# Final FFN group spread over eight PSUM banks, final norm shared by three engines, gate recurrences split over two blocks

A Trainium2 kernel in raw Bass, reviewed for correctness before it was run.

## The reference

~~~python
import jax, jax.numpy as jnp
from jax import lax
import numpy as np
D_MODEL = 1024
BATCH = 1
SEQ = 1024
DEPTH = 1
CHUNK = 64
D_MIX = D_MODEL
ATT_HEADS = 8
ATT_KV_HEADS = 2
ATT_GROUP = ATT_HEADS // ATT_KV_HEADS
ATT_HEAD_DIM = 64
WINDOW = 128
WINDOW_CHUNKS = WINDOW // CHUNK
ML_HEADS = 4
ML_QK_DIM = 64
ML_V_DIM = 128
ML_CONV = 4
ML_F_BIAS_LO = 3.0
ML_F_BIAS_HI = 6.0
FFN_DIM = 2816
FFN_CONV = 3
EPS = 1e-6
ATT_Q_W = ATT_HEADS * ATT_HEAD_DIM
ATT_KV_W = ATT_KV_HEADS * ATT_HEAD_DIM
ML_QK_W = ML_HEADS * ML_QK_DIM
ML_V_W = ML_HEADS * ML_V_DIM
SPLIT_WIDTHS = (ATT_Q_W, ATT_KV_W, ATT_KV_W, ML_QK_W, ML_QK_W, ML_V_W, ML_V_W, ML_HEADS, ML_HEADS)
IN_W = ATT_Q_W + 2 * ATT_KV_W + 2 * ML_QK_W + 2 * ML_V_W + 2 * ML_HEADS
F_GATE_OFF = IN_W - ML_HEADS
kernel_name = 'hymba_swa_sink_mlstm_convffn'
def rmsnorm(x, g):
    x32 = x.astype(jnp.float32)
    y = x32 * lax.rsqrt(jnp.mean(x32 * x32, axis=-1, keepdims=True) + EPS)
    return (y * g.astype(jnp.float32)).astype(x.dtype)
def causal_dwconv(x, w, b):
    k = w.shape[0]
    s = x.shape[1]
    xp = jnp.pad(x, ((0, 0), (k - 1, 0), (0, 0)))
    out = b
    for j in range(k):
        out = out + xp[:, j:j + s, :] * w[j]
    return out
def shift_chunks(t, j):
    if j == 0:
        return t
    pad = [(0, 0), (j, 0)] + [(0, 0)] * (t.ndim - 2)
    return jnp.pad(t, pad)[:, :t.shape[1]]
def window_sink_attention(q, k, v, sinks):
    b, s, _ = q.shape
    nc = s // CHUNK
    q = q.reshape(b, nc, CHUNK, ATT_KV_HEADS, ATT_GROUP, ATT_HEAD_DIM)
    k = k.reshape(b, nc, CHUNK, ATT_KV_HEADS, ATT_HEAD_DIM)
    v = v.reshape(b, nc, CHUNK, ATT_KV_HEADS, ATT_HEAD_DIM)
    shifts = range(WINDOW_CHUNKS - 1, -1, -1)
    k_band = jnp.concatenate([shift_chunks(k, j) for j in shifts], axis=2)
    v_band = jnp.concatenate([shift_chunks(v, j) for j in shifts], axis=2)
    key_shift = np.repeat(np.arange(WINDOW_CHUNKS - 1, -1, -1), CHUNK)
    valid = jnp.arange(nc)[:, None] >= key_shift[None, :]
    scores = jnp.einsum('bnqkgd,bnskd->bnkgqs', q, k_band).astype(jnp.float32) * (ATT_HEAD_DIM ** -0.5)
    scores = jnp.where(valid[None, :, None, None, None, :], scores, -jnp.inf)
    sink = sinks.astype(jnp.float32).reshape(1, 1, ATT_KV_HEADS, ATT_GROUP, 1)
    lse = jnp.logaddexp(jax.nn.logsumexp(scores, axis=-1), sink)
    probs = jnp.exp(scores - lse[..., None]).astype(v.dtype)
    out = jnp.einsum('bnkgqs,bnskd->bnqkgd', probs, v_band)
    return out.reshape(b, s, ATT_Q_W)
def mlstm_chunkwise(q, k, v, i_pre, f_pre):
    b, s, _ = q.shape
    nc = s // CHUNK
    def heads(t, d):
        return t.astype(jnp.float32).reshape(b, nc, CHUNK, ML_HEADS, d).transpose(0, 3, 1, 2, 4)
    def gate(t):
        return t.astype(jnp.float32).reshape(b, nc, CHUNK, ML_HEADS).transpose(0, 3, 1, 2)
    q = heads(q, ML_QK_DIM)
    k = heads(k, ML_QK_DIM) * (ML_QK_DIM ** -0.5)
    v = heads(v, ML_V_DIM)
    log_i = gate(i_pre)
    log_f = jax.nn.log_sigmoid(gate(f_pre))
    cum_f = jnp.cumsum(log_f, axis=-1)
    tot_f = cum_f[..., -1]
    g = tot_f[..., None] - cum_f + log_i
    m_loc = jnp.max(g, axis=-1)
    w = jnp.exp(g - m_loc[..., None])
    c_loc = jnp.einsum('bhnl,bhnlk,bhnlv->bhnkv', w, k, v)
    n_loc = jnp.einsum('bhnl,bhnlk->bhnk', w, k)
    def step(carry, xs):
        c_st, n_st, m_st = carry
        c_l, n_l, m_l, f_l = xs
        m_new = jnp.maximum(f_l + m_st, m_l)
        a = jnp.exp(f_l + m_st - m_new)
        e = jnp.exp(m_l - m_new)
        c_new = a[..., None, None] * c_st + e[..., None, None] * c_l
        n_new = a[..., None] * n_st + e[..., None] * n_l
        return (c_new, n_new, m_new), (c_st, n_st, m_st)
    init = (jnp.zeros((b, ML_HEADS, ML_QK_DIM, ML_V_DIM), jnp.float32),
            jnp.zeros((b, ML_HEADS, ML_QK_DIM), jnp.float32),
            jnp.zeros((b, ML_HEADS), jnp.float32))
    xs = tuple(jnp.moveaxis(t, 2, 0) for t in (c_loc, n_loc, m_loc, tot_f))
    _, (c_prev, n_prev, m_prev) = lax.scan(step, init, xs)
    c_prev = jnp.moveaxis(c_prev, 0, 2)
    n_prev = jnp.moveaxis(n_prev, 0, 2)
    m_prev = jnp.moveaxis(m_prev, 0, 2)
    tri = jnp.tril(jnp.ones((CHUNK, CHUNK), dtype=bool))
    d = cum_f[..., :, None] - cum_f[..., None, :] + log_i[..., None, :]
    d = jnp.where(tri, d, -jnp.inf)
    m_t = jnp.maximum(cum_f + m_prev[..., None], jnp.max(d, axis=-1))
    s_qk = jnp.einsum('bhntk,bhnsk->bhnts', q, k) * jnp.exp(d - m_t[..., None])
    w_inter = jnp.exp(cum_f + m_prev[..., None] - m_t)
    num = (jnp.einsum('bhnts,bhnsv->bhntv', s_qk, v)
           + w_inter[..., None] * jnp.einsum('bhntk,bhnkv->bhntv', q, c_prev))
    den = jnp.sum(s_qk, axis=-1) + w_inter * jnp.einsum('bhntk,bhnk->bhnt', q, n_prev)
    h = num / jnp.maximum(jnp.abs(den), jnp.exp(-m_t))[..., None]
    return h.transpose(0, 2, 3, 1, 4).reshape(b, s, ML_V_W)
def hybrid_mixer(h, w_in, b_in, w_qk_conv, b_qk_conv, sinks, g_att, g_ml, w_out):
    z = h @ w_in + b_in
    idx = [int(i) for i in np.cumsum(SPLIT_WIDTHS)[:-1]]
    aq, ak, av, mq, mk, mv, mo, mi, mf = jnp.split(z, idx, axis=-1)
    mqk = jax.nn.silu(causal_dwconv(jnp.concatenate([mq, mk], axis=-1), w_qk_conv, b_qk_conv))
    mq, mk = jnp.split(mqk, 2, axis=-1)
    att = window_sink_attention(aq, ak, av, sinks)
    ml = mlstm_chunkwise(mq, mk, mv, mi, mf)
    ml = (jax.nn.sigmoid(mo.astype(jnp.float32)) * ml).astype(h.dtype)
    b, s, _ = h.shape
    att = rmsnorm(att, g_att)
    ml = rmsnorm(ml.reshape(b, s, ML_HEADS, ML_V_DIM), g_ml.reshape(ML_HEADS, ML_V_DIM)).reshape(b, s, ML_V_W)
    return jnp.concatenate([att, ml], axis=-1) @ w_out
def conv_ffn(h, w_up, w_conv, b_conv, w_down):
    u = causal_dwconv(h @ w_up, w_conv, b_conv)
    gate, up = jnp.split(u, 2, axis=-1)
    return (jax.nn.silu(gate) * up) @ w_down
def setup_inputs(seed: int = 0) -> dict:
    key = jax.random.key(seed)
    ks = jax.random.split(key, 16)
    f32 = jnp.float32
    def nrm(k, shape, scale):
        return jax.random.normal(k, shape, f32) * scale
    b_in = nrm(ks[3], (DEPTH, IN_W), 0.02)
    b_in = b_in.at[:, F_GATE_OFF:].add(jnp.linspace(ML_F_BIAS_LO, ML_F_BIAS_HI, ML_HEADS, dtype=f32))
    return {
        'x': nrm(ks[0], (BATCH, SEQ, D_MODEL), 1.0),
        'norm1_g': 1.0 + nrm(ks[1], (DEPTH, D_MODEL), 0.02),
        'w_in': nrm(ks[2], (DEPTH, D_MODEL, IN_W), D_MODEL ** -0.5),
        'b_in': b_in,
        'w_qk_conv': nrm(ks[4], (DEPTH, ML_CONV, 2 * ML_QK_W), ML_CONV ** -0.5),
        'b_qk_conv': nrm(ks[5], (DEPTH, 2 * ML_QK_W), 0.02),
        'attn_sinks': nrm(ks[6], (DEPTH, ATT_HEADS), 0.5),
        'g_att_out': 1.0 + nrm(ks[7], (DEPTH, ATT_Q_W), 0.02),
        'g_ml_out': 1.0 + nrm(ks[8], (DEPTH, ML_V_W), 0.02),
        'w_out': nrm(ks[9], (DEPTH, D_MIX, D_MODEL), D_MIX ** -0.5),
        'norm2_g': 1.0 + nrm(ks[10], (DEPTH, D_MODEL), 0.02),
        'w_up': nrm(ks[11], (DEPTH, D_MODEL, 2 * FFN_DIM), D_MODEL ** -0.5),
        'w_ffn_conv': nrm(ks[12], (DEPTH, FFN_CONV, 2 * FFN_DIM), FFN_CONV ** -0.5),
        'b_ffn_conv': nrm(ks[13], (DEPTH, 2 * FFN_DIM), 0.02),
        'w_down': nrm(ks[14], (DEPTH, FFN_DIM, D_MODEL), FFN_DIM ** -0.5),
        'final_g': 1.0 + nrm(ks[15], (D_MODEL,), 0.02),
    }
def reference(x, norm1_g, w_in, b_in, w_qk_conv, b_qk_conv, attn_sinks, g_att_out, g_ml_out,
              w_out, norm2_g, w_up, w_ffn_conv, b_ffn_conv, w_down, final_g):
    for l in range(DEPTH):
        h = rmsnorm(x, norm1_g[l])
        x = x + hybrid_mixer(h, w_in[l], b_in[l], w_qk_conv[l], b_qk_conv[l], attn_sinks[l],
                             g_att_out[l], g_ml_out[l], w_out[l])
        h = rmsnorm(x, norm2_g[l])
        x = x + conv_ffn(h, w_up[l], w_ffn_conv[l], b_ffn_conv[l], w_down[l])
    return rmsnorm(x, final_g)
_drawn_inputs = setup_inputs
def setup_inputs(seed=0):
    import zlib
    import numpy as np
    out = dict(_drawn_inputs(seed))
    spreads = {}
    factors = {'b_qk_conv': 4.654,
     'attn_sinks': 8.0,
     'g_att_out': 5.317,
     'g_ml_out': 5.47,
     'norm2_g': 5.164,
     'b_ffn_conv': 5.125,
     'final_g': 2.866}
    for name, (base, spread) in spreads.items():
        noise = np.random.default_rng([zlib.crc32(name.encode()), seed]).standard_normal(out[name].shape)
        drawn = base * np.exp(spread * noise) if base else spread * noise
        out[name] = __import__('jax').numpy.asarray(drawn.astype(out[name].dtype))
    for name, factor in factors.items():
        out[name] = (out[name] * factor).astype(out[name].dtype)
    return out
~~~

## The kernel before

This version passed the check below.

Parts that the change does not touch are left out, as marked.

~~~python
from contextlib import ExitStack
import concourse.bass as bass
from concourse import mybir
ALU = mybir.AluOpType
ACT = mybir.ActivationFunctionType
AX_X = mybir.AxisListType.X
F32 = mybir.dt.float32
F32R = mybir.dt.float32r
P = 128
D = 1024
S = 1024
NK = D // P
NT = S // P
HALF = 512
CHUNK = 64
NC = S // CHUNK
EPS = 1e-6
ATT_HEADS = 8
KV_HEADS = 2
HD = 64
ML_HEADS = 4
ML_QK = 64
ML_V = 128
ATT_SCALE = HD ** -0.5
ML_SCALE = ML_QK ** -0.5
ML_TAPS = 4
F = 2816
FT = F // P
FFN_TAPS = 3
PAIRS = 2
GROUPS = FT // PAIRS
AQ, AK, AV, MQ, MK, MV, MO = 0, 4, 5, 6, 8, 10, 14
ZT = 18
GATES = ZT * P
VEC_ROWS = {}
# ... lines 36 to 40 left out
VEC_A = _n
VEC_B = 2 * 2 * FT
VEC_C = 2 * FT
VECS = VEC_A + VEC_B + VEC_C
ROW_LOGF, ROW_CUM, ROW_CUM0, ROW_G, ROW_RESET, ROW_MAX, ROW_PREV, ROW_INTER, ROW_M, ROW_NEGMAX = range(1, 11)
SLOT = 4096
SLOTS = 51
NORM_TILES = 6
START = [("x", 0), ("x", 1), ("x", 2), ("w", 0), ("x", 3), ("h", 0), ("h", 1), ("h", 2), ("x", 4), ("h", 3),
         ("h", 4), ("h", 5), ("x", 5), ("h", 6), ("h", 7), ("w", 1), ("x", 6), ("x", 7)]\
    + [("h", _n) for _n in range(NK, 2 * NK)]
ATT_BLOCK = 8
# ... lines 53 to 56 left out
RAW_COUNT = {}
# ... lines 58 to 61 left out
WO_COUNT = {}
# ... lines 63 to 66 left out
def hymba_kernel(nc, x, norm1_g, w_in, b_in, w_qk_conv, b_qk_conv, attn_sinks, g_att_out, g_ml_out,
# ... lines 68 to 74 left out
    negmax_d = nc.dram_tensor("negmax_rows", (ML_HEADS, S), F32, kind="Internal").ap()
    inter_d = nc.dram_tensor("inter_rows", (ML_HEADS, S), F32, kind="Internal").ap()
    with ExitStack() as ctx:
        def sb(name, shape, dt=F32):
            return ctx.enter_context(nc.sbuf_tensor(name, shape, dt))
        def sem(name):
            return ctx.enter_context(nc.semaphore(name))
# ... lines 82 to 173 left out
        pz = [ctx.enter_context(nc.psum_tensor(f"pz{s}", [P, 2 * HALF], F32)) for s in range(2)]
        pd = [ctx.enter_context(nc.psum_tensor(f"pd{s}", [P, HALF], F32)) for s in range(4)]
        bank = [pz[0][:, 0:HALF], pz[0][:, HALF:], pz[1][:, 0:HALF], pz[1][:, HALF:]] + [p[:, :] for p in pd]
        names = """vec_loaded gain_loaded gain_turned gain_ready small_loaded gate_w_loaded const_made mem_made vec_turned vec_ready
# ... lines 178 to 183 left out
            att_scored att_topped att_exped att_summed att_scaled att_v_turned att_v_made
            att_p_turned att_p_made att_done att_kept att_squared dve_step
            ml_scored ml_k_turned ml_v_turned ml_o_turned ml_summed ml_stated
            ml_gate_made ml_v_made ml_k_made ml_p_made ml_state_made ml_den ml_inv ml_divided ml_kept ml_squared ml_ones
            att_folded norm_rooted norm_made
            mix_scaled mix_turned mix_hi_made mix_lo_made out_done x1_added x1_squared x1_mean x1_rooted
            x1_rstd x1_scaled h2_turned h2_f_made h2_hi_made h2_lo_made
            ffn_hi_made ffn_split up_done conv_first conv_tap conv_made silu_made prod_made
            act_hi_made act_split down_done down_added final_g_loaded
            x2_squared x2_mean x2_rooted x2_rstd y_made y_stored""".split()
        s = {n: sem(n) for n in names}
        x_loaded = [sem(f"x_loaded{i}") for i in range(NT)]
        x_reloaded = [sem(f"x_reloaded{i}") for i in range(2)]
        raw_loaded = [sem(f"raw_loaded{i}") for i in range(2)]
        wo_loaded = [sem(f"wo_loaded{i}") for i in range(2)]
        ffn_loaded = [sem(f"ffn_loaded{i}") for i in range(2)]
        block = ctx.enter_context(nc.Block())
        def x_bank(n):
            return bank[n] if n < NK else bank[(1, 3, 4, 5, 6, 7, 4, 5)[n - NK]]
        def h2_bank(i, half):
            return bank[4 + half] if i == NT - 1 else bank[half]
        def keys(n):
            return (0, CHUNK) if n == 0 else ((n - 1) * CHUNK, 2 * CHUNK)
        def x1(i, half):
            if half == 0:
                return zq[:, 2 * i:2 * i + 2, :, :].rearrange("p n j d -> p (n j d)").rearrange("p (c t) -> p c t", c=4)
            return z[:, MV:MV + 4, i * P:(i + 1) * P]
        def h2(part, k):
            if k < 6:
                return (h2_hi_a, h2_lo_a)[part][:, k, :]
            return h2_b[:, 2 * part + k - 6, :]
        @block.sync
        def _(sp):
            def load_x(tiles):
                for i in tiles:
                    sp.dma_start(x_in[:, i, :], x_d[i * P:(i + 1) * P, :]).then_inc(x_loaded[i], 16)
            load_x(range(NT // 2))
            for b in range(1, ZT + 1):
                j = b - 1
                if b >= 2:
                    sp.wait_ge(s["z_split"], b - 1)
                dst = raw[:, b % 2, :].rearrange("p (k n) -> p k n", k=NK)
                if j < 4:
# ... lines 227 to 230 left out
                else:
                    sp.dma_start(dst, w_in_d[:, :, j * P:(j + 1) * P]).then_inc(raw_loaded[b % 2], 16)
                if b == 1:
                    load_x(range(NT // 2, NT))
            for k in range(NK):
                if k < 2:
                    sp.wait_ge(s["z_split"], ZT + k)
                else:
                    sp.wait_ge(s["wo_split"], k - 1)
                if k < 4:
                    kv, a = k // 2, k % 2
# ... lines 242 to 245 left out
                else:
                    r = 512 + (k - 4) * P
                    sp.dma_start(raw[:, (k + 1) % 2, :], w_out_d[r:r + P, :]).then_inc(wo_loaded[(k + 1) % 2], 16)
            for i in range(NT):
                if i < 2:
                    sp.wait_ge(s["ml_squared"], NT)
                else:
                    sp.wait_ge(s["x1_squared"], 2 * (i - 1))
                sp.dma_start(x_again[:, i % 2, :], x_d[i * P:(i + 1) * P, :]).then_inc(x_reloaded[i % 2], 16)
            def up_tile(c):
                return w_up_d[:, :, bass.ds(c * P, P)]
# ... lines 257 to 259 left out
            def load_group(g, last):
                sp.wait_ge(s["ffn_split"], 6 * g + 1)
                load_up(0, 2 * g + 1)
                sp.wait_ge(s["ffn_split"], 6 * g + 2)
                load_up(1, FT + 2 * g + 1)
                for m in range(PAIRS):
                    sp.wait_ge(s["ffn_split"], 6 * g + 3 + m)
                    sp.dma_start(raw[:, m, :], w_down_d[:, bass.ds(2 * g + m, 1), :]).then_inc(ffn_loaded[m], 16)
                if not last:
                    sp.wait_ge(s["ffn_split"], 6 * g + 5)
                    load_up(0, 2 * g + 2)
                    sp.wait_ge(s["ffn_split"], 6 * g + 6)
                    load_up(1, FT + 2 * g + 2)
            sp.wait_ge(s["ml_summed"], NT)
            sp.dma_start(final_gb[:, :], final_g.partition_broadcast(P)).then_inc(s["final_g_loaded"], 16)
            sp.wait_ge(s["wo_split"], NK)
            load_up(0, 0)
            load_up(1, FT)
            with sp.Fori(0, GROUPS - 1) as g:
                load_group(g, False)
            load_group(GROUPS - 1, True)
            for i in range(NT):
                sp.wait_ge(s["y_made"], i + 1)
                sp.dma_start(out_d[i * P:(i + 1) * P, :], y[i][:, :]).then_inc(s["y_stored"], 16)
            sp.wait_ge(s["y_stored"], 16 * NT)
        @block.gpsimd
        def _(pool):
            nc.gpsimd.memset(ident[:, :], 0.0).then_inc(s["mem_made"], 1)
            nc.gpsimd.memset(eps[:, :], EPS).then_inc(s["mem_made"], 1)
            nc.gpsimd.memset(one[:, :], 1.0).then_inc(s["mem_made"], 1)
            r = VEC_ROWS
            pool.dma_start(vec_rows[0:NK, 0, :], norm1_g[0, :].rearrange("(n p) -> n p", p=P))\
                .then_inc(s["gain_loaded"], 16)
            pool.dma_start(gate_w[:, :, :], w_in_d[:, :, GATES:GATES + 2 * ML_HEADS]).then_inc(s["gate_w_loaded"], 16)
            pool.wait_ge(s["mem_made"], 1)
            nc.gpsimd.affine_select(out=ident[:, :], in_=ident[:, :], compare_op=ALU.not_equal, fill=1.0,
                                    base=0, pattern=[[-1, P]], channel_multiplier=1).then_inc(s["const_made"], 1)
            nc.gpsimd.memset(raw[:, 0, :], 0.0).then_inc(s["gate_w_cleared"], 1)
            nc.gpsimd.memset(fold[:, :], 0.0).then_inc(s["mem_made"], 1)
            nc.gpsimd.memset(pair_rows[0:ML_HEADS, :, :], 1.0).then_inc(s["mem_made"], 1)
            nc.gpsimd.memset(reset[:, :], 1.0).then_inc(s["mem_made"], 1)
            nc.gpsimd.memset(m_prev[:, :], 0.0).then_inc(s["mem_made"], 1)
            for kv in range(KV_HEADS):
                pool.dma_start(vec_rows[r["b_in"]:r["b_in"] + 4, 0, kv * HD:(kv + 1) * HD],
# ... lines 304 to 322 left out
            for a, col in ((0, 0), (32, ML_HEADS)):
                pool.dma_start(gate_b[a:a + ML_HEADS, :], b_in[0, GATES + col:GATES + col + ML_HEADS]
                               .rearrange("(n a) -> n a", a=1)).then_inc(s["small_loaded"], 16)
            pool.dma_start(sinks[:, :], attn_sinks[0, :].partition_broadcast(P)).then_inc(s["small_loaded"], 16)
            pool.wait_ge(s["mem_made"], 7)
            nc.gpsimd.memset(reset[:, 0:S:P], 0.0).then_inc(s["const_made"], 1)
            for n, off in enumerate((0, 64, -64)):
                if n:
                    pool.wait_ge(s["const_made"], 2 + n)
                nc.gpsimd.affine_select(out=fold[:, :], in_=fold[:, :], compare_op=ALU.not_equal, fill=1.0,
                                        base=off, pattern=[[-1, P]], channel_multiplier=1)\
                    .then_inc(s["const_made"], 1)
            nc.gpsimd.affine_select(out=pair_rows[0:ML_HEADS, :, :].rearrange("h r (e d) -> h r e d", e=2),
# ... lines 336 to 338 left out
                .then_inc(s["const_made"], 1)
            pool.wait_ge(s["x_turned"], 16)
            nc.gpsimd.memset(row_a[0:36, :], 0.0).then_inc(s["const_made"], 1)
            nc.gpsimd.memset(row_c[0:ML_HEADS, :], 0.0).then_inc(s["const_made"], 1)
            pool.wait_ge(s["inter_made"], 1)
            pool.dma_start(inter_d, row_c[0:ML_HEADS, :]).then_inc(s["rows_stored"], 16)
            pool.wait_ge(s["row_step"], ROW_NEGMAX)
            pool.dma_start(negmax_d, row_d[0:ML_HEADS, :]).then_inc(s["rows_stored"], 16)
            pool.wait_ge(s["rows_stored"], 32)
            for h in range(ML_HEADS):
                pool.dma_start(decay[:, h, :], negmax_d[h, :].partition_broadcast(P))\
# ... lines 350 to 352 left out
            for i in range(NT):
                pool.wait_ge(s["decay_exp"], i + 1)
                d = decay[:, :, i * P:(i + 1) * P]
                nc.gpsimd.affine_select(out=d, in_=d, compare_op=ALU.is_ge, fill=0.0, base=0,
                                        pattern=[[0, ML_HEADS], [1, P]], channel_multiplier=-1)\
                    .then_inc(s["decay_made"], 1)
            for n in range(NC):
                _, kw = keys(n)
                pool.wait_ge(s["att_summed"], 3 * n + 3)
                p = probs[:, n % 2, :, 0:kw]
                nc.gpsimd.tensor_tensor(p, p, inv[:, n % 2, :].unsqueeze(2).to_broadcast([P, 4, kw]), ALU.mult)\
                    .then_inc(s["att_scaled"], 1)
        @block.scalar
        def _(act):
            act.wait_ge(s["mem_made"], 3)
            def x_square(i):
                act.wait_ge(x_loaded[i], 16)
                nc.scalar.activation(junk0[:, :], x_in[:, i, :], ACT.Square, accum_out=ssq[:, i:i + 1])\
                    .then_inc(s["x_squared"], 1)
                act.wait_ge(s["x_squared"], i + 1)
                nc.scalar.activation(root[:, i:i + 1], ssq[:, i:i + 1], ACT.Sqrt, bias=eps[:, :], scale=1.0 / D)\
                    .then_inc(s["x_rooted"], 1)
            def h_high(n):
# ... lines 376 to 379 left out
                nc.scalar.activation(h_hi[:, k, half * HALF:(half + 1) * HALF], x_bank(n), ACT.Copy,
                                     scale=column("g1", k)).then_inc(s["h_hi_made"], 1)
            def weight_high(b):
                if b == 0:
# ... lines 384 to 386 left out
                if b >= 2:
                    act.wait_ge(s["z_done"], b - 1)
                nc.scalar.activation(w_hi[b % 2][:, :], raw[:, b % 2, :], ACT.Copy).then_inc(s["z_hi_made"], 1)
            for kind, n in START:
                {"x": x_square, "h": h_high, "w": weight_high}[kind](n)
            def z_keep(b):
                act.wait_ge(s["z_done"], b + 1)
                src = pz[b % 2]
                if b == 0:
# ... lines 396 to 403 left out
                    act.wait_ge(s["f_abs"], 1)
                    nc.scalar.activation(row_c[32:36, :], row_c[32:36, :], ACT.Exp, scale=-1.0).then_inc(s["f_exp"], 1)
                    act.wait_ge(s["f_exp"], 1)
                    nc.scalar.activation(row_c[32:36, :], row_c[32:36, :], ACT.Ln, bias=one[32:36, :])\
# ... lines 408 to 469 left out
            def ml_v_keep(i):
# ... lines 471 to 475 left out
                nc.scalar.activation(ml_v[:, i % 2, :, 0:ML_V], bank[5].rearrange("p (h d) -> p h d", h=ML_HEADS),
                                     ACT.Copy).then_inc(s["ml_v_made"], 1)
            for b in range(ZT + 1):
                if b + 2 <= ZT:
                    weight_high(b + 2)
                if b == ATT_BLOCK - 1:
                    att_v_keep()
                for half in range(2):
                    n = att_step(b + 1, half)
                    if half == 1 and b == ATT_BLOCK - 2:
                        decay_exps()
                    if 0 <= n < NC:
                        att_exps(n)
                    if half == 0:
                        z_keep(b)
                        if b == 2:
                            gate_exps()
                    if n == 20:
                        ml_v_keep(0)
                    if n >= 0 and conv_step(n) in (7, 15):
                        for m in range(2):
                            silu_qk(conv_step(n) // 8 * 2 + m)
            def ml_gate_keep(i):
                act.wait_ge(s["ml_o_turned"], i + 1)
                if i == 0:
# ... lines 501 to 514 left out
            def norm_roots(i0, i1):
                nc.scalar.activation(r_ml0[:, i0 * ML_HEADS:i1 * ML_HEADS],
                                     sq_ml[:, i0:i1, :].rearrange("p i h -> p (i h)"), ACT.Sqrt,
                                     bias=eps[:, :], scale=1.0 / ML_V).then_inc(s["norm_rooted"], 1)
            wo_high(0)
            for i in range(NT):
# ... lines 521 to 532 left out
            nc.scalar.activation(r_att0[:, :], bank[4][:, 0:NC], ACT.Sqrt, bias=eps[:, :],
                                 scale=1.0 / (ATT_HEADS * HD)).then_inc(s["norm_rooted"], 1)
            def mix_high(i):
                act.wait_ge(s["mix_turned"], i + 1)
# ... lines 537 to 540 left out
            def h2_high(i):
                act.wait_ge(s["h2_f_made"], i + 1)
                t = slice(i * P, (i + 1) * P)
                nc.scalar.activation(h2_hi_a[:, :, t], h2_f[:, 0:6, :], ACT.Copy)
                nc.scalar.activation(h2_b[:, 0:2, t], h2_f[:, 6:8, :], ACT.Copy).then_inc(s["h2_hi_made"], 1)
            def x1_square(i, half):
                act.wait_ge(s["x1_added"], 2 * i + half + 1)
# ... lines 548 to 574 left out
            h2_high(NT - 1)
            def group(g, first, last):
                def load_count(m):
                    return (3 * g + m // 2 + 1) * 16
                def high(m, dst):
                    act.wait_ge(ffn_loaded[m % 2], load_count(m))
                    nc.scalar.activation(dst, raw[:, m % 2, :], ACT.Copy).then_inc(s["ffn_hi_made"], 1)
                def first_tap(m):
                    pair, up = m // 2, m % 2
                    act.wait_ge(s["up_done"], 4 * g + m + 1)
                    if not first:
                        act.wait_ge(s["act_split"], 2 * g + pair - 1)
                    c = 2 * g + pair + FT * up
                    bias = vec[:, bass.ds(c + VEC_ROWS["b_ffn"], 1)]
# ... lines 589 to 592 left out
                def silu_high(pair):
                    act.wait_ge(s["conv_made"], 4 * g + 2 * pair + 1)
                    nc.scalar.activation(conv_g[:, pair, :], conv_g[:, pair, :], ACT.Silu).then_inc(s["silu_made"], 1)
                    act.wait_ge(s["prod_made"], 2 * g + pair + 1)
                    if not first and pair == 0:
                        act.wait_ge(s["down_done"], 16 * g)
                    nc.scalar.activation(act_hi[:, pair, :], conv_g[:, pair, :], ACT.Copy)\
                        .then_inc(s["act_hi_made"], 1)
# ... lines 601 to 622 left out
            for i in range(NT):
                if i:
                    act.wait_ge(s["x2_squared"], i)
                for half in range(2):
                    act.wait_ge(s["down_added"], 16 * (GROUPS - 1) + 2 * i + half + 1)
                    last = nc.scalar.activation(ysq[:, half * HALF:(half + 1) * HALF]
                                                .rearrange("p (c t) -> p c t", c=4), x1(i, half), ACT.Square,
                                                accum_out=ss3[:, i, half:half + 1])
                last.then_inc(s["x2_squared"], 1)
                act.wait_ge(s["x2_mean"], i + 1)
                nc.scalar.activation(root[:, i:i + 1], ms3[:, i:i + 1], ACT.Sqrt, bias=eps[:, :], scale=1.0 / D)\
                    .then_inc(s["x2_rooted"], 1)
        @block.vector
        def _(dve):
            steps = [0]
            def after(ins):
                steps[0] += 1
                ins.then_inc(s["dve_step"], 1)
                dve.wait_ge(s["dve_step"], steps[0])
            dve.wait_ge(s["gain_turned"], 1)
            nc.vector.tensor_copy(vec[:, 0:NK], bank[7][:, 0:NK]).then_inc(s["gain_ready"], 1)
            def spread_gates():
# ... lines 645 to 650 left out
            def x_scale(i):
                dve.wait_ge(s["x_rooted"], i + 1)
                nc.vector.reciprocal(rstd[:, i:i + 1], root[:, i:i + 1]).then_inc(s["x_rstd"], 1)
                dve.wait_ge(s["x_rstd"], i + 1)
                nc.vector.tensor_scalar(x_hat[:, i, :], x_in[:, i, :], rstd[:, i:i + 1], None, ALU.mult)\
# ... lines 656 to 669 left out
                    spread_gates()
                {"x": x_scale, "h": h_low, "w": weight_low}[kind](n)
            dve.wait_ge(s["vec_turned"], 3)
            nc.vector.tensor_copy(vec[:, NK:VEC_A], bank[4][:, NK:VEC_A])
            nc.vector.tensor_copy(vec[:, VEC_A:VEC_A + VEC_B], bank[5][:, 0:VEC_B])
            nc.vector.tensor_copy(vec[:, VEC_A + VEC_B:VECS], bank[6][:, 0:VEC_C]).then_inc(s["vec_ready"], 1)
            def row(ins, step):
                ins.then_inc(s["row_step"], 1)
                dve.wait_ge(s["row_step"], step)
            def gate_rows():
                a, b, c, d = (r[0:ML_HEADS, :] for r in (row_a, row_b, row_c, row_d))
                b32, c32, d32 = (r[32:36, :] for r in (row_b, row_c, row_d))
                dve.wait_ge(s["f_ln"], 1)
                row(nc.vector.scalar_tensor_tensor(out=b32, in0=b32, scalar=0.0, in1=c32, op0=ALU.min,
                                                   op1=ALU.subtract), ROW_LOGF)
                row(nc.vector.tensor_tensor_scan(d32, reset[32:36, :], b32, 0.0, ALU.mult, ALU.add), ROW_CUM)
                row(nc.vector.tensor_copy(b, d32), ROW_CUM0)
                dve.wait_ge(s["gi_ready"], 1)
                row(nc.vector.tensor_tensor(a, a, b, ALU.subtract), ROW_G)
                row(nc.vector.tensor_copy(c[:, P:S:P], b[:, P - 1:S - P:P]), ROW_RESET)
                row(nc.vector.tensor_tensor_scan(d, c, a, 0.0, ALU.add, ALU.max), ROW_MAX)
                row(nc.vector.tensor_tensor(m_prev[:, 1:NT], b[:, P - 1:S - P:P], d[:, P - 1:S - P:P], ALU.add),
                    ROW_PREV)
                row(nc.vector.tensor_tensor(c.rearrange("h (i t) -> h i t", t=P),
                                            m_prev[:, :].unsqueeze(2).to_broadcast([ML_HEADS, NT, P]),
                                            d.rearrange("h (i t) -> h i t", t=P), ALU.subtract), ROW_INTER)
                row(nc.vector.tensor_tensor(b, b, d, ALU.add), ROW_M)
                row(nc.vector.tensor_scalar(d, d, -1.0, None, ALU.mult), ROW_NEGMAX)
            def conv_tap(m):
                n, back = m // ML_TAPS, m % ML_TAPS
                j = MQ + n
                w = column("w_qk", 4 * (ML_TAPS - 1 - back) + n)
                if back == 0:
# ... lines 703 to 705 left out
                    nc.vector.tensor_scalar(qk_acc[:, n % 2, :], z[:, j, :], w, column("b_qk", n), ALU.mult,
                                            ALU.add).then_inc(s["qk_tap"], 1)
                else:
                    dve.wait_ge(s["qk_tap"], m)
# ... lines 710 to 805 left out
            for b in range(ZT + 1):
                for half in range(2):
                    n = att_step(b + 1, half)
                    if 0 <= n < NC:
                        att_top(n)
                    if half == 0 and b + 2 <= ZT:
                        weight_low(b + 2)
                    if 0 <= n - 2 < NC:
                        att_p_keep(n - 2)
                    if 0 <= n - 3 < NC:
                        att_keep(n - 3)
                    if n < 0 and half == 0 and b == 0:
                        gate_rows()
                    if half == 1 and b == ATT_BLOCK - 2:
                        decay_args()
                    if 0 <= n < NC:
                        att_sum(n)
                    if n >= 0 and conv_step(n) < 4 * ML_TAPS:
                        conv_tap(conv_step(n))
                    if n in (8, 10):
                        scale_q((n - 8) // 2)
                    if n == 19:
# ... lines 828 to 830 left out
            def ml_carry(i):
# ... lines 832 to 835 left out
                for r in range(2):
                    new = state[:, (i + 1) % 2, r, :]
                    add = bank[7][:, r * 256:r * 256 + ML_V + 1]
                    if i == 0:
                        nc.vector.tensor_copy(new, add).then_inc(s["ml_state_made"], 1)
                    else:
                        nc.vector.scalar_tensor_tensor(out=new, in0=state[:, i % 2, r, :],
                                                       scalar=carry[:, r, i:i + 1], in1=add, op0=ALU.mult,
                                                       op1=ALU.add).then_inc(s["ml_state_made"], 1)
            def ml_out(i):
                u = i % 2
# ... lines 847 to 850 left out
                nc.vector.scalar_tensor_tensor(out=d4, in0=num[:, :, :, ML_V], scalar=-1.0,
                                               in1=gates_t[:, 1, i, :].rearrange("p (r e) -> p e r", r=2),
                                               op0=ALU.mult, op1=ALU.max).then_inc(s["ml_den"], 1)
                dve.wait_ge(s["ml_den"], 2 * i + 1)
                nc.vector.tensor_tensor(d4, num[:, :, :, ML_V], d4, ALU.max).then_inc(s["ml_den"], 1)
# ... lines 856 to 858 left out
                for e in range(2):
                    nc.vector.tensor_tensor(ml_t[:, u, e:ML_HEADS:2, :], num[:, e, :, 0:ML_V],
                                            inv_den[:, u, 2 * e:2 * e + 2].unsqueeze(2).to_broadcast([P, 2, ML_V]),
                                            ALU.mult).then_inc(s["ml_divided"], 1)
                dve.wait_ge(s["ml_divided"], 2 * i + 2)
                dve.wait_ge(s["ml_gate_made"], i + 1)
                nc.vector.tensor_tensor(z[:, MV:MV + 4, i * P:(i + 1) * P], ml_t[:, u, :, :],
                                        ml_gate[:, u, :, :], ALU.mult).then_inc(s["ml_kept"], 1)
            def norms(i0, i1):
                nc.vector.reciprocal(r_ml[:, i0:i1, :].rearrange("p i h -> p (i h)"),
                                     r_ml0[:, i0 * ML_HEADS:i1 * ML_HEADS]).then_inc(s["norm_made"], 1)
            def mix_scale(i):
                dve.wait_ge(s["norm_made"], 2 if i < NORM_TILES else 3)
                for n in (2 * i, 2 * i + 1):
                    v = zq[:, n, :, :]
# ... lines 874 to 919 left out
            def up_low(m):
                dve.wait_ge(s["ffn_hi_made"], m + 1)
                nc.vector.tensor_tensor(w_lo[m][:, :], raw[:, m, :], w_hi[m][:, :].bitcast(F32), ALU.subtract)\
                    .then_inc(s["ffn_split"], 1)
            ml_carry(0)
            wo_low(0)
# ... lines 926 to 956 left out
            def group(g, first, last):
                def low(m, dst, hi):
                    dve.wait_ge(s["ffn_hi_made"], 6 * g + m + 1)
                    nc.vector.tensor_tensor(dst, raw[:, m % 2, :], hi.bitcast(F32), ALU.subtract)\
                        .then_inc(s["ffn_split"], 1)
                def taps(m):
                    pair, up = m // 2, m % 2
# ... lines 964 to 966 left out
                    nc.vector.scalar_tensor_tensor(out=dst[:, 1:], in0=pz[up][:, 0:S - 1],
                                                   scalar=vec[:, bass.ds(c + (VEC_A + 2 * FT), 1)], in1=dst[:, 1:],
                                                   op0=ALU.mult, op1=ALU.add).then_inc(s["conv_tap"], 1)
                    dve.wait_ge(s["conv_tap"], 4 * g + m + 1)
                    nc.vector.scalar_tensor_tensor(out=dst[:, 2:], in0=pz[up][:, 0:S - 2],
                                                   scalar=vec[:, bass.ds(c + VEC_A, 1)], in1=dst[:, 2:],
                                                   op0=ALU.mult, op1=ALU.add).then_inc(s["conv_made"], 1)
                def product(pair):
                    dve.wait_ge(s["silu_made"], 2 * g + pair + 1)
                    dve.wait_ge(s["conv_made"], 4 * g + 2 * pair + 2)
                    nc.vector.tensor_tensor(conv_g[:, pair, :], conv_g[:, pair, :], conv_u[:, pair, :], ALU.mult)\
                        .then_inc(s["prod_made"], 1)
                def act_low(pair):
                    dve.wait_ge(s["act_hi_made"], 2 * g + pair + 1)
                    nc.vector.tensor_tensor(act_lo[:, pair, :], conv_g[:, pair, :], act_hi[:, pair, :].bitcast(F32),
                                            ALU.subtract).then_inc(s["act_split"], 1)
                low(2, w_lo[0][:, :], w_hi[0][:, :])
                taps(0)
                low(3, w_lo[1][:, :], w_hi[1][:, :])
                taps(1)
                if not first:
                    adds(g - 1, 0, 6)
                product(0)
                if not first:
                    adds(g - 1, 6, 16)
                act_low(0)
                for m in range(PAIRS):
                    low(4 + m, wd_lo[:, m, :], wd_hi[:, m, :])
                if not last:
                    low(6, w_lo[0][:, :], w_hi[0][:, :])
                taps(2)
                if not last:
                    low(7, w_lo[1][:, :], w_hi[1][:, :])
                taps(3)
                product(1)
                act_low(1)
            def add(g, n):
                dve.wait_ge(s["down_done"], 16 * g + n + 1)
                v = x1(n // 2, n % 2)
                nc.vector.tensor_tensor(v, v, bank[4 + n % 4].rearrange("p (c t) -> p c t", c=4), ALU.add)\
                    .then_inc(s["down_added"], 1)
            def adds(g, a, b):
                for n in range(a, b):
                    add(g, n)
            group(0, True, False)
            with dve.Fori(1, GROUPS - 1) as g:
                group(g, False, False)
            group(GROUPS - 1, False, True)
            dve.wait_ge(s["final_g_loaded"], 16)
            def finish(i):
                dve.wait_ge(s["x2_squared"], i + 1)
                nc.vector.tensor_tensor(ms3[:, i:i + 1], ss3[:, i, 0:1], ss3[:, i, 1:2], ALU.add)\
                    .then_inc(s["x2_mean"], 1)
                dve.wait_ge(s["x2_rooted"], i + 1)
                nc.vector.reciprocal(rstd[:, i:i + 1], root[:, i:i + 1]).then_inc(s["x2_rstd"], 1)
                dve.wait_ge(s["x2_rstd"], i + 1)
                for half in range(2):
                    c = slice(half * HALF, (half + 1) * HALF)
                    last = nc.vector.scalar_tensor_tensor(
                        out=y[i][:, c].rearrange("p (c t) -> p c t", c=4), in0=x1(i, half), scalar=rstd[:, i:i + 1],
                        in1=final_gb[:, c].rearrange("p (c t) -> p c t", c=4), op0=ALU.mult, op1=ALU.mult)
                last.then_inc(s["y_made"], 1)
            for i in range(NT):
                adds(GROUPS - 1, 2 * i, 2 * i + 2)
                if i:
                    finish(i - 1)
            finish(NT - 1)
        @block.tensor
        def _(pe):
            mm = nc.tensor.matmul
            pe.wait_ge(s["const_made"], 1)
# ... lines 1038 to 1050 left out
            for i in range(NT // 2):
                turn_x(i, range(NK))
            def project(dst, hi, lo, xs, halves=(0, 1), beside=None, parts_made=None):
                for k in range(NK):
                    if parts_made is not None:
# ... lines 1056 to 1065 left out
                return ins
            def h1(part, k):
                return (h_hi, h_lo)[part][:, k, :]
            def turn_second(features):
# ... lines 1070 to 1268 left out
            for i in range(NT):
# ... lines 1270 to 1272 left out
                if i == NT - 1:
                    pe.wait_ge(s["att_squared"], NC)
                    pe.wait_ge(s["ml_k_made"], NT)
                    mm(bank[4][:, 0:NC], fold[:, :], sq_att[:, :], start=True, stop=True).then_inc(s["att_folded"], 1)
                ml_sum(i)
                if i + 2 < NT:
# ... lines 1279 to 1284 left out
                    if i:
                        turn_h2(i - 1)
                out_project(i, beside)
            def up(g, m):
                q = (0, 1, 2, 3)[m]
                pe.wait_ge(s["ffn_split"], 6 * g + q + 1)
                pe.wait_ge(s["conv_made"], 4 * g + m - 1)
                u = m % 2
                project(pz[u], w_hi[u], w_lo[u], h2).then_inc(s["up_done"], 1)
            def down(g):
                pe.wait_ge(s["act_split"], 2 * g + 2)
                pe.wait_ge(s["ffn_split"], 6 * g + 6)
                for n in range(2 * NT):
                    i, c = n // 2, slice((n % 2) * HALF, (n % 2 + 1) * HALF)
                    if isinstance(g, int) and g == 0:
                        if n >= 4:
                            pe.wait_ge(s["down_added"], n - 3)
                    else:
                        pe.wait_ge(s["down_added"], 16 * g + n - 3)
                    dst = bank[4 + n % 4]
                    for k in range(PAIRS):
                        ah, al = (v[:, k, i * P:(i + 1) * P] for v in (act_hi, act_lo))
                        mm(dst, ah, wd_hi[:, k, c], start=k == 0, stop=False)
                        mm(dst, ah, wd_lo[:, k, c], start=False, stop=False)
                        ins = mm(dst, al, wd_hi[:, k, c], start=False, stop=k == PAIRS - 1)
                    ins.then_inc(s["down_done"], 1)
            pe.wait_ge(s["h2_lo_made"], NT - 1)
            for m in range(2):
                pe.wait_ge(s["ffn_split"], m + 1)
                project(pz[m], w_hi[m], w_lo[m], h2, (0,))
                if m == 0:
                    turn_h2(NT - 1)
            pe.wait_ge(s["h2_lo_made"], NT)
            for m in range(2):
                project(pz[m], w_hi[m], w_lo[m], h2, (1,)).then_inc(s["up_done"], 1)
            up(0, 2)
# ... lines 1321 to 1323 left out
            down(0)
            up(1, 2)
            up(1, 3)
            with pe.Fori(2, GROUPS) as g:
                up(g, 0)
                up(g, 1)
                down(g - 1)
                up(g, 2)
                up(g, 3)
            down(GROUPS - 1)
_INS = ["x", "norm1_g", "w_in", "b_in", "w_qk_conv", "b_qk_conv", "attn_sinks", "g_att_out", "g_ml_out", "w_out",
        "norm2_g", "w_up", "w_ffn_conv", "b_ffn_conv", "w_down", "final_g"]
_OUT = ((1, S, D), "float32")
def kernel(**inputs):
    import numpy as _np
    import concourse.bacc as _bacc
    from concourse import mybir as _mybir
    from concourse.bass_utils import run_bass_kernel_spmd as _run
    nc = _bacc.Bacc("TRN2", target_bir_lowering=False, num_devices=1)
    arrays, args = {}, []
    for name in _INS:
        a = _np.ascontiguousarray(inputs[name])
        arrays[f"in_{name}"] = a
        args.append(nc.dram_tensor(f"in_{name}", a.shape, _mybir.dt.from_np(a.dtype), kind="ExternalInput").ap())
    out = nc.dram_tensor("out_0", _OUT[0], _mybir.dt.from_np(_np.dtype(_OUT[1])), kind="ExternalOutput").ap()
# ... lines 1349 to 1352 left out
~~~

## The change

The change shortens the kernel's tail and removes stalls. The last down projection starts pair 0 while pair 1 is still in the convolution, using all eight PSUM banks through `last_bank`. The final normalisation gives half 0 to VectorE and half 1 to ScalarE (scale by `rstd`) followed by GpSimd (multiply by `final_gb`); VectorE does both halves of the last tile. The gate recurrences are cut into sums and maxima over two projection blocks, `gate_exps` moves one block later, and one down-projection add is pulled ahead of `taps(1)`.

~~~diff
--- before.py
+++ after.py
@@ -189,9 +189,9 @@
             mix_scaled mix_turned mix_hi_made mix_lo_made out_done x1_added x1_squared x1_mean x1_rooted
             x1_rstd x1_scaled h2_turned h2_f_made h2_hi_made h2_lo_made
             ffn_hi_made ffn_split up_done conv_first conv_tap conv_made silu_made prod_made
             act_hi_made act_split down_done down_added final_g_loaded
-            x2_squared x2_mean x2_rooted x2_rstd y_made y_stored""".split()
+            x2_squared x2_mean x2_rooted x2_rstd y_scaled y_made y2_made y_stored""".split()
         s = {n: sem(n) for n in names}
         x_loaded = [sem(f"x_loaded{i}") for i in range(NT)]
         x_reloaded = [sem(f"x_reloaded{i}") for i in range(2)]
         raw_loaded = [sem(f"raw_loaded{i}") for i in range(2)]
@@ -201,8 +201,15 @@
         def x_bank(n):
             return bank[n] if n < NK else bank[(1, 3, 4, 5, 6, 7, 4, 5)[n - NK]]
         def h2_bank(i, half):
             return bank[4 + half] if i == NT - 1 else bank[half]
+        def last_bank(n):
+            return bank[(4 + n) % 8]
+        def final_scale(i, half):
+            c = slice(half * HALF, (half + 1) * HALF)
+            return nc.vector.scalar_tensor_tensor(
+                out=y[i][:, c].rearrange("p (c t) -> p c t", c=4), in0=x1(i, half), scalar=rstd[:, i:i + 1],
+                in1=final_gb[:, c].rearrange("p (c t) -> p c t", c=4), op0=ALU.mult, op1=ALU.mult)
         def keys(n):
             return (0, CHUNK) if n == 0 else ((n - 1) * CHUNK, 2 * CHUNK)
         def x1(i, half):
             if half == 0:
@@ -279,8 +286,9 @@
                 load_group(g, False)
             load_group(GROUPS - 1, True)
             for i in range(NT):
                 sp.wait_ge(s["y_made"], i + 1)
+                sp.wait_ge(s["y2_made"], i + 1)
                 sp.dma_start(out_d[i * P:(i + 1) * P, :], y[i][:, :]).then_inc(s["y_stored"], 16)
             sp.wait_ge(s["y_stored"], 16 * NT)
         @block.gpsimd
         def _(pool):
@@ -361,8 +369,13 @@
                 pool.wait_ge(s["att_summed"], 3 * n + 3)
                 p = probs[:, n % 2, :, 0:kw]
                 nc.gpsimd.tensor_tensor(p, p, inv[:, n % 2, :].unsqueeze(2).to_broadcast([P, 4, kw]), ALU.mult)\
                     .then_inc(s["att_scaled"], 1)
+            pool.wait_ge(s["final_g_loaded"], 16)
+            for i in range(NT - 1):
+                pool.wait_ge(s["y_scaled"], i + 1)
+                nc.gpsimd.tensor_tensor(y[i][:, HALF:], y[i][:, HALF:], final_gb[:, HALF:], ALU.mult)\
+                    .then_inc(s["y2_made"], 1)
         @block.scalar
         def _(act):
             act.wait_ge(s["mem_made"], 3)
             def x_square(i):
@@ -487,9 +500,9 @@
                     if 0 <= n < NC:
                         att_exps(n)
                     if half == 0:
                         z_keep(b)
-                        if b == 2:
+                        if b == 3:
                             gate_exps()
                     if n == 20:
                         ml_v_keep(0)
                     if n >= 0 and conv_step(n) in (7, 15):
@@ -631,8 +644,12 @@
                 last.then_inc(s["x2_squared"], 1)
                 act.wait_ge(s["x2_mean"], i + 1)
                 nc.scalar.activation(root[:, i:i + 1], ms3[:, i:i + 1], ACT.Sqrt, bias=eps[:, :], scale=1.0 / D)\
                     .then_inc(s["x2_rooted"], 1)
+                if i < NT - 1:
+                    act.wait_ge(s["x2_rstd"], i + 1)
+                    nc.scalar.activation(y[i][:, HALF:].rearrange("p (c t) -> p c t", c=4), x1(i, 1), ACT.Copy,
+                                         scale=rstd[:, i:i + 1]).then_inc(s["y_scaled"], 1)
         @block.vector
         def _(dve):
             steps = [0]
             def after(ins):
@@ -675,19 +692,25 @@
             nc.vector.tensor_copy(vec[:, VEC_A + VEC_B:VECS], bank[6][:, 0:VEC_C]).then_inc(s["vec_ready"], 1)
             def row(ins, step):
                 ins.then_inc(s["row_step"], 1)
                 dve.wait_ge(s["row_step"], step)
-            def gate_rows():
+            def gate_rows(part):
                 a, b, c, d = (r[0:ML_HEADS, :] for r in (row_a, row_b, row_c, row_d))
                 b32, c32, d32 = (r[32:36, :] for r in (row_b, row_c, row_d))
+                if part == 0:
+                    gate_sums(a, b, c, b32, c32, d32)
+                else:
+                    gate_maxima(a, b, c, d)
+            def gate_sums(a, b, c, b32, c32, d32):
                 dve.wait_ge(s["f_ln"], 1)
                 row(nc.vector.scalar_tensor_tensor(out=b32, in0=b32, scalar=0.0, in1=c32, op0=ALU.min,
                                                    op1=ALU.subtract), ROW_LOGF)
                 row(nc.vector.tensor_tensor_scan(d32, reset[32:36, :], b32, 0.0, ALU.mult, ALU.add), ROW_CUM)
                 row(nc.vector.tensor_copy(b, d32), ROW_CUM0)
                 dve.wait_ge(s["gi_ready"], 1)
                 row(nc.vector.tensor_tensor(a, a, b, ALU.subtract), ROW_G)
                 row(nc.vector.tensor_copy(c[:, P:S:P], b[:, P - 1:S - P:P]), ROW_RESET)
+            def gate_maxima(a, b, c, d):
                 row(nc.vector.tensor_tensor_scan(d, c, a, 0.0, ALU.add, ALU.max), ROW_MAX)
                 row(nc.vector.tensor_tensor(m_prev[:, 1:NT], b[:, P - 1:S - P:P], d[:, P - 1:S - P:P], ALU.add),
                     ROW_PREV)
                 row(nc.vector.tensor_tensor(c.rearrange("h (i t) -> h i t", t=P),
@@ -813,10 +836,10 @@
                     if 0 <= n - 2 < NC:
                         att_p_keep(n - 2)
                     if 0 <= n - 3 < NC:
                         att_keep(n - 3)
-                    if n < 0 and half == 0 and b == 0:
-                        gate_rows()
+                    if half == 0 and b in (0, 1):
+                        gate_rows(b)
                     if half == 1 and b == ATT_BLOCK - 2:
                         decay_args()
                     if 0 <= n < NC:
                         att_sum(n)
@@ -982,11 +1005,13 @@
                                             ALU.subtract).then_inc(s["act_split"], 1)
                 low(2, w_lo[0][:, :], w_hi[0][:, :])
                 taps(0)
                 low(3, w_lo[1][:, :], w_hi[1][:, :])
+                if not first:
+                    adds(g - 1, 0, 1)
                 taps(1)
                 if not first:
-                    adds(g - 1, 0, 6)
+                    adds(g - 1, 1, 6)
                 product(0)
                 if not first:
                     adds(g - 1, 6, 16)
                 act_low(0)
@@ -1002,9 +1027,10 @@
                 act_low(1)
             def add(g, n):
                 dve.wait_ge(s["down_done"], 16 * g + n + 1)
                 v = x1(n // 2, n % 2)
-                nc.vector.tensor_tensor(v, v, bank[4 + n % 4].rearrange("p (c t) -> p c t", c=4), ALU.add)\
+                src = last_bank(n) if isinstance(g, int) and g == GROUPS - 1 else bank[4 + n % 4]
+                nc.vector.tensor_tensor(v, v, src.rearrange("p (c t) -> p c t", c=4), ALU.add)\
                     .then_inc(s["down_added"], 1)
             def adds(g, a, b):
                 for n in range(a, b):
                     add(g, n)
@@ -1019,14 +1045,11 @@
                     .then_inc(s["x2_mean"], 1)
                 dve.wait_ge(s["x2_rooted"], i + 1)
                 nc.vector.reciprocal(rstd[:, i:i + 1], root[:, i:i + 1]).then_inc(s["x2_rstd"], 1)
                 dve.wait_ge(s["x2_rstd"], i + 1)
-                for half in range(2):
-                    c = slice(half * HALF, (half + 1) * HALF)
-                    last = nc.vector.scalar_tensor_tensor(
-                        out=y[i][:, c].rearrange("p (c t) -> p c t", c=4), in0=x1(i, half), scalar=rstd[:, i:i + 1],
-                        in1=final_gb[:, c].rearrange("p (c t) -> p c t", c=4), op0=ALU.mult, op1=ALU.mult)
-                last.then_inc(s["y_made"], 1)
+                final_scale(i, 0).then_inc(s["y_made"], 1)
+                if i == NT - 1:
+                    final_scale(i, 1).then_inc(s["y2_made"], 1)
             for i in range(NT):
                 adds(GROUPS - 1, 2 * i, 2 * i + 2)
                 if i:
                     finish(i - 1)
@@ -1290,25 +1313,43 @@
                 pe.wait_ge(s["ffn_split"], 6 * g + q + 1)
                 pe.wait_ge(s["conv_made"], 4 * g + m - 1)
                 u = m % 2
                 project(pz[u], w_hi[u], w_lo[u], h2).then_inc(s["up_done"], 1)
+            def down_parts(dst, k, n, first, last):
+                i, c = n // 2, slice((n % 2) * HALF, (n % 2 + 1) * HALF)
+                ah, al = (v[:, k, i * P:(i + 1) * P] for v in (act_hi, act_lo))
+                mm(dst, ah, wd_hi[:, k, c], start=first, stop=False)
+                mm(dst, ah, wd_lo[:, k, c], start=False, stop=False)
+                return mm(dst, al, wd_hi[:, k, c], start=False, stop=last)
             def down(g):
                 pe.wait_ge(s["act_split"], 2 * g + 2)
                 pe.wait_ge(s["ffn_split"], 6 * g + 6)
                 for n in range(2 * NT):
-                    i, c = n // 2, slice((n % 2) * HALF, (n % 2 + 1) * HALF)
                     if isinstance(g, int) and g == 0:
                         if n >= 4:
                             pe.wait_ge(s["down_added"], n - 3)
                     else:
                         pe.wait_ge(s["down_added"], 16 * g + n - 3)
-                    dst = bank[4 + n % 4]
                     for k in range(PAIRS):
-                        ah, al = (v[:, k, i * P:(i + 1) * P] for v in (act_hi, act_lo))
-                        mm(dst, ah, wd_hi[:, k, c], start=k == 0, stop=False)
-                        mm(dst, ah, wd_lo[:, k, c], start=False, stop=False)
-                        ins = mm(dst, al, wd_hi[:, k, c], start=False, stop=k == PAIRS - 1)
+                        ins = down_parts(bank[4 + n % 4], k, n, k == 0, k == PAIRS - 1)
                     ins.then_inc(s["down_done"], 1)
+            def down_last(g):
+                pe.wait_ge(s["act_split"], 2 * g + 1)
+                pe.wait_ge(s["ffn_split"], 6 * g + 5)
+                for n in range(8):
+                    if n < 4:
+                        pe.wait_ge(s["down_added"], 16 * g + n - 3)
+                    else:
+                        pe.wait_ge(s["conv_made"], 4 * g + 3 + (n - 4) // 2)
+                    down_parts(last_bank(n), 0, n, True, False)
+                pe.wait_ge(s["act_split"], 2 * g + 2)
+                pe.wait_ge(s["ffn_split"], 6 * g + 6)
+                for n in range(8):
+                    down_parts(last_bank(n), 1, n, False, True).then_inc(s["down_done"], 1)
+                for n in range(8, 16):
+                    pe.wait_ge(s["down_added"], 16 * g + n - 7)
+                    down_parts(last_bank(n), 0, n, True, False)
+                    down_parts(last_bank(n), 1, n, False, True).then_inc(s["down_done"], 1)
             pe.wait_ge(s["h2_lo_made"], NT - 1)
             for m in range(2):
                 pe.wait_ge(s["ffn_split"], m + 1)
                 project(pz[m], w_hi[m], w_lo[m], h2, (0,))
@@ -1329,9 +1370,9 @@
                 up(g, 1)
                 down(g - 1)
                 up(g, 2)
                 up(g, 3)
-            down(GROUPS - 1)
+            down_last(GROUPS - 1)
 _INS = ["x", "norm1_g", "w_in", "b_in", "w_qk_conv", "b_qk_conv", "attn_sinks", "g_att_out", "g_ml_out", "w_out",
         "norm2_g", "w_up", "w_ffn_conv", "b_ffn_conv", "w_down", "final_g"]
 _OUT = ((1, S, D), "float32")
 def kernel(**inputs):
~~~

## The check

The check is the build for the chip, then a run in the instruction-level simulator with its race detector on. The run must end, and the outputs must be finite and agree with the reference within bounds. The ways it can end:

A. it passes
B. a data race: two accesses to the same memory (SBUF, PSUM or DRAM) that nothing orders, a PSUM bank conflict among them
C. a semaphore race: a wait that different increments can meet, or an increment or clear that is not ordered with a wait and can change what the wait sees
D. deadlock or hang: instructions wait on each other for ever, whether the build finds the cycle, the simulator stops, or the run times out
E. NaN or inf turns up in an output or on the way
F. wrong values: finite, but they differ from the reference by more than the check allows
G. a read of memory that was never written or still holds another tile's data, or an access out of bounds
H. the build refuses the kernel: no space, an operand or instruction that the hardware rules do not allow, or a check of the builder such as low-precision accumulation
I. the chip stops the program with an error

## The review, before the run

**Output semaphores (least trust).** SP stores tile i after `sp.wait_ge(s["y_made"], i + 1)` and `sp.wait_ge(s["y2_made"], i + 1)`.
- `y_made` has one producer, VectorE, with 8 increments in order.
- `y2_made` has two producers. GpSimd raises it 7 times (`for i in range(NT - 1)`). VectorE raises it once, with `final_scale(i, 1).then_inc(s["y2_made"], 1)` at i = 7.

The question is whether anything orders VectorE's increment after GpSimd's.
- `finish(7)` waits for `x2_squared` 8, `x2_rooted` 8 and `x2_rstd` 8. Those come from ScalarE and VectorE.
- ScalarE raises `y_scaled` to 7 and goes straight on to tile 7's squares. It never waits for GpSimd.
- Only SP waits on `y2_made`, and only SP waits on `y_stored`. No edge runs from GpSimd back to VectorE.

The wait for 7 can therefore be met by GpSimd's seven increments, or by six of them plus VectorE's. In the second case the DMA reads `y[6][:, HALF:]` while GpSimd may still be multiplying it in place. Lower waits are ambiguous in the same way if GpSimd lags further. Only the wait for 8 is unambiguous.

Likely timing hides this. Between `y_scaled` 7 and VectorE's increment lie two squares, a root, a mean, a reciprocal and two scales, against one GpSimd multiply. That is timing, not order. A separate semaphore for tile 7's second half, or a VectorE wait for `y2_made` 7, would close it.

**`down_last(10)`, banks.**
- n = 0..3 use banks 4..7 and wait for `down_added` 157..160. These are exactly the adds of group 9's n = 12..15. Safe.
- n = 4,5 use `pz[0]` and wait for `conv_made` 43 (`taps(2)`). n = 6,7 use `pz[1]` and wait for 44 (`taps(3)`). ScalarE's first tap comes before those in-place taps. Safe.
- n = 8..15 wait for `down_added` 161..168, the add of n − 8 in the same bank. Safe.
- Each of the eight open accumulation groups owns a whole 2 KiB bank. By the Trainium skill's "PSUM — Partial Sum Buffer", a start clears bits only within its own bank, so pair 1 adds correctly.
- `add` picks `last_bank(n)` only for the Python integer 10, so loop trips keep the old banks.

**Operands and counts.**
- `act_split` 21 and `ffn_split` 65 cover pair 0's `act_hi`/`act_lo` and `wd_hi`/`wd_lo`. 22 and 66 cover pair 1.
- `down_done` still rises in n order from 161 to 176, as `add` expects.

**Deadlock in the FFN.** `adds(g - 1, 0, 1)` before `taps(1)` needs down(g−1) n = 0. PE reaches that after `up(g, 1)`, which needs only `conv_made` 4g and `ffn_split` 6g+2, both from the previous group. There is no cycle. In the tail, ScalarE's `x2_rstd` wait depends on adds that ScalarE does not block.

**Gate split.** The `row_step` sequence stays 1..5, then 6..10, in VectorE program order. `weight_low(3)` now sits between the parts and needs only ScalarE's `weight_high(3)`. `gate_exps` now follows `z_keep(3)`, so it needs `z_done` 4. PE would deadlock only if it waited for the gate exponentials before block 3's projection. That part of PE's stream is not shown, so a small doubt remains.

**y memory and operands.** ScalarE writes `y[i]` after `x2_rstd`, which VectorE raises after adds that follow the last `up`. GpSimd waits for `y_scaled` and `final_g_loaded`. Neither half of `x1` is written again. The `[P, 4, 128]` views match, no PSUM operand goes to GpSimd, and Copy with a per-partition scale is already used in `h_high`.

**Numerics.** (x·rstd)·g in fp32 matches the old product to rounding.

Chances: A 0.24, B 0.06, C 0.60, D 0.06, E 0.005, F 0.015, G 0.01, H 0.01, I 0.00.
Forecast: C.

## The result

The version failed with a semaphore race.

~~~text
SemaphoreRace: DVE (I-2585) increments semaphore 212:y2_made from 7 to 8 and is not ordered after SP (I-279)'s wait for it >= 1, which can be met by Pool (I-414) (incremented it to 1) and also by this update: on hardware the wait may pass after either.
~~~

## The repair

A later version passed the same check. Against the failing version:

~~~diff
--- before.py
+++ after.py
@@ -280,20 +280,23 @@
             sp.wait_ge(s["ml_summed"], NT)
             sp.dma_start(final_gb[:, :], final_g.partition_broadcast(P)).then_inc(s["final_g_loaded"], 16)
             sp.wait_ge(s["wo_split"], NK)
             load_up(0, 0)
             load_up(1, FT)
             with sp.Fori(0, GROUPS - 1) as g:
                 load_group(g, False)
             load_group(GROUPS - 1, True)
             for i in range(NT):
-                sp.wait_ge(s["y_made"], i + 1)
-                sp.wait_ge(s["y2_made"], i + 1)
+                if i < NT - 1:
+                    sp.wait_ge(s["y_made"], i + 1)
+                    sp.wait_ge(s["y2_made"], i + 1)
+                else:
+                    sp.wait_ge(s["y_made"], NT + 1)
                 sp.dma_start(out_d[i * P:(i + 1) * P, :], y[i][:, :]).then_inc(s["y_stored"], 16)
             sp.wait_ge(s["y_stored"], 16 * NT)
         @block.gpsimd
         def _(pool):
             nc.gpsimd.memset(ident[:, :], 0.0).then_inc(s["mem_made"], 1)
             nc.gpsimd.memset(eps[:, :], EPS).then_inc(s["mem_made"], 1)
             nc.gpsimd.memset(one[:, :], 1.0).then_inc(s["mem_made"], 1)
             r = VEC_ROWS
             pool.dma_start(vec_rows[0:NK, 0, :], norm1_g[0, :].rearrange("(n p) -> n p", p=P))\
@@ -1042,19 +1045,19 @@
             def finish(i):
                 dve.wait_ge(s["x2_squared"], i + 1)
                 nc.vector.tensor_tensor(ms3[:, i:i + 1], ss3[:, i, 0:1], ss3[:, i, 1:2], ALU.add)\
                     .then_inc(s["x2_mean"], 1)
                 dve.wait_ge(s["x2_rooted"], i + 1)
                 nc.vector.reciprocal(rstd[:, i:i + 1], root[:, i:i + 1]).then_inc(s["x2_rstd"], 1)
                 dve.wait_ge(s["x2_rstd"], i + 1)
                 final_scale(i, 0).then_inc(s["y_made"], 1)
                 if i == NT - 1:
-                    final_scale(i, 1).then_inc(s["y2_made"], 1)
+                    final_scale(i, 1).then_inc(s["y_made"], 1)
             for i in range(NT):
                 adds(GROUPS - 1, 2 * i, 2 * i + 2)
                 if i:
                     finish(i - 1)
             finish(NT - 1)
         @block.tensor
         def _(pe):
             mm = nc.tensor.matmul
             pe.wait_ge(s["const_made"], 1)
~~~

## Which parts matter

Each of these was run through the same check:

- only the part of the repair at lines 289 to 290 (from `sp.wait_ge(s["y_made"], i + 1)`) of the failing version: failed with a semaphore race, as before
- only the part of the repair at lines 1051 to 1051 (from `final_scale(i, 1).then_inc(s["y2_made"], 1)`) of the failing version: deadlocked ("DeadlockException: Deadlock detected! / simulate(): machine quiescent with 5 timeline(s) still parked — deadlock: /   core 0 I-300: parked on SemWait { wait: SyncWait { sync_type: semaphore, id: 212, ant_name: Some("y2_made"), wait_mode: sem_ge_imm, wait_value: Some(8), wait_reg: None }, receive_overhead_ns: 0 }")

## Why

**The fault.** The semaphore `y2_made` has two producers that nothing orders.
- GpSimd raises it in its loop `for i in range(NT - 1)`, after the multiply of `y[i][:, HALF:]`. That is seven increments.
- VectorE raises it once, for the last tile, with `final_scale(i, 1).then_inc(s["y2_made"], 1)` under `if i == NT - 1:`.

SP consumes it with `sp.wait_ge(s["y2_made"], i + 1)`, for values 1 to 8. The value says how many increments have arrived, not which engine made them.

**Why no edge exists.** VectorE's increment follows its waits in `finish(7)` for `x2_squared`, `x2_rooted` and `x2_rstd`. ScalarE and VectorE raise those three. ScalarE raises `y_scaled` to 7, then continues with the squares of tile 7 without waiting for GpSimd. The last GpSimd multiply and the VectorE increment both follow that ScalarE step, and neither follows the other. Only SP waits on `y2_made`, and only SP waits on `y_stored`, so nothing leads from GpSimd's final multiplies back to VectorE.

**The arithmetic of the message.** SP's wait for 1 should mean that GpSimd has finished tile 0. A count of 1 can equally be GpSimd's first increment or VectorE's only one. The same holds for every wait up to 7: i GpSimd increments plus VectorE's one satisfy `i + 1`, and SP may then send `y[i]` while its second half is still being multiplied in place. Only the wait for 8 needs all eight increments.

The tool saw VectorE move the count "from 7 to 8". In the simulated run, GpSimd was therefore already done, and the order happened to be the intended one. The checker objects that nothing in the program forces it.

**The repair.** The change at line 1051 sends VectorE's last increment to `y_made`. GpSimd then alone raises `y2_made`, and VectorE alone raises `y_made`, nine times in its own order. This line removes the race. Run alone, it got past the semaphore race and stopped with SP parked on `y2_made` at 8.

That stop is a shortage, not a cycle. SP on its last trip waits for an eighth increment, but GpSimd's loop gives seven and the former eighth now goes to `y_made`.

The change at lines 289 to 290 supplies the matching counts. For the first seven tiles SP waits on both semaphores as before. For the last tile it waits only for `y_made` at `NT + 1`, which is 9 and needs both VectorE halves of tile 7. Run alone, this part still failed with a semaphore race, because VectorE still raised `y2_made`. By the counts it would also have hung, since `y_made` would stop at 8; that outcome was not the one reported.

Both parts are needed: one for the race, the other for the count. Together they cure the fault and do not merely silence the check, because each wait on `y_made` or `y2_made` can now be met only by the increments of one engine in program order.

**Not involved.** The repair leaves `last_bank`, `down_last`, the moved add, the split of `gate_rows` and the move of `gate_exps` unchanged, and the repaired version passed.

**Not settled.** Another repair would keep the shared semaphore and have VectorE wait for `y2_made` at 7 before its increment. That orders the producers, but whether the checker accepts it is not run. No run shows a wrong output value caused by this race.

## On a chip

Harm is possible: if GpSimd lagged until VectorE's last increment, SP could store the second half of a tile before its multiply by `final_gb` was complete, giving wrong values and no error. The code shows that no order prevents this, and the Trainium skill's "DMA: Bandwidth & Descriptors" reports stale reads on trn2 from the same kind of mistake, where increments of a later DMA filled the count awaited for an earlier one. No chip run is shown, and the count "from 7 to 8" indicates that in the simulated run GpSimd finished in time.

## The review in hindsight

The review forecast C and named the cause. The deciding step was to list the producers of `y2_made` and ask "whether anything orders VectorE's increment after GpSimd's". It then followed `finish(7)` back through its waits, saw that ScalarE "never waits for GpSimd", and saw that only SP reads `y2_made` and `y_stored`.

It led with the wait for 7 and put the others second: "Lower waits are ambiguous in the same way if GpSimd lags further." The tool reported the wait for 1. The mechanism is the same. The checker judges order rather than lag, so all seven lower waits were equally exposed, whatever the likely timing.

Its remark that timing likely hides the fault fits the reported step from 7 to 8. Of its two suggested cures, a VectorE wait for `y2_made` 7 was not run. The other, a separate semaphore for tile 7's second half, is close to the actual repair, which uses VectorE's existing `y_made`. The banks and FFN counts that it called safe stayed unchanged in the version that passed.

## What to carry to other kernels

When a change splits the work on one buffer between engines, list every engine that increments each completion semaphore. A wait below the full total need not show which increments arrived, unless the increments it does not count are ordered after those it counts or after the wait. A special case for the last trip that moves to another engine is a likely place for a second producer; one cure is a semaphore that only that engine raises. When an increment moves, recount the waits as well: here either half of the repair alone failed, one with the race and the other with a wait for an eighth increment that no longer existed.
